# A change to a kernel

A Trainium2 kernel in raw Bass. Each change is traced through the code before it is run; then its result is given, and at the end why.

## The inputs

From the reference program:

~~~python
D_MODEL = 1024
BATCH = 1
SEQ = 256
DEPTH = 2
N_MIXERS = 3
RET_HEADS = 4
RET_QK_DIM = D_MODEL // RET_HEADS
RET_V_DIM = 2 * D_MODEL // RET_HEADS
RET_CHUNK = 256
S5_WIDTH = D_MODEL
S5_GROUP = 16
S5_GROUPS = S5_WIDTH // S5_GROUP
S5_STATE = 64
S5_CHUNK = 1024
S5_DT_MIN = 1e-3
S5_DT_MAX = 1e-1
MOBA_HEADS = 8
MOBA_HEAD_DIM = D_MODEL // MOBA_HEADS
MOBA_BLOCK = 256
MOBA_TOPK = 3
MOBA_Q_CHUNK = 32
D_FF = 3584
N_EXPERTS = 8
TOP_K = 2
MOE_BLOCK = 256
NORM_EPS = 1e-6
NEG_INF = -1e30
kernel_name = 'hybrid_retention_s5_moba_moe_trunk'
~~~

The reference program's inputs, by name, type and shape:

~~~text
x: float32 [1, 256, 1024]
norm_mix: float32 [2, 1024]
norm_ffn: float32 [2, 1024]
norm_final: float32 [1024]
ret_w_in: float32 [1, 1024, 6144]
ret_gn: float32 [1, 2048]
ret_w_out: float32 [1, 2048, 1024]
s5_w_in: float32 [1, 1024, 1024]
s5_a_re: float32 [1, 64, 64]
s5_a_im: float32 [1, 64, 64]
s5_log_step: float32 [1, 64]
s5_b_re: float32 [1, 64, 64, 16]
s5_b_im: float32 [1, 64, 64, 16]
s5_c_re: float32 [1, 64, 16, 64]
s5_c_im: float32 [1, 64, 16, 64]
s5_d: float32 [1, 1024]
s5_w_out: float32 [1, 1024, 2048]
moba_w_in: float32 [0, 1024, 3072]
moba_w_out: float32 [0, 1024, 1024]
ffn_w_gate: float32 [1, 1024, 3584]
ffn_w_up: float32 [1, 1024, 3584]
ffn_w_down: float32 [1, 3584, 1024]
moe_router: float32 [1, 1024, 8]
moe_w_gate: float32 [1, 8, 1024, 3584]
moe_w_up: float32 [1, 8, 1024, 3584]
moe_w_down: float32 [1, 8, 3584, 1024]
~~~

## The kernel

This version passes the check below. Parts that the changes do not touch are left out, as marked.

~~~python
import math
from contextlib import ExitStack
import numpy as np
import concourse.bass as bass
from concourse import mybir
F32 = mybir.dt.float32
F32R = mybir.dt.float32r
I32 = mybir.dt.int32
ALU = mybir.AluOpType
ACT = mybir.ActivationFunctionType
AX_X = mybir.AxisListType.X
P = 128
D = 1024
SEQ = 256
TT = SEQ // P
KT = D // P
EPS = 1e-6
HEADS = 4
# ... lines 19 to 23 left out
FRAME = 64
FRAMES = SEQ // STEP // FRAME
QUARTERS = 4
QPAIRS = PAIRS // QUARTERS
# ... lines 28 to 31 left out
STEPS = FF // FC
FT = FC // P
EXPERTS = 8
SLOTS = P
UNIT = 2048
RAW = 6
SPLIT = 3
AHEAD = 3
FFN_UNITS = 6 * STEPS
RET_U0 = 0
RET_UNITS = 8 * HEADS
FFN_U0 = RET_U0 + RET_UNITS
# ... lines 44 to 46 left out
MOE_U0 = S5_U0 + S5_IN_UNITS + S5_OUT_UNITS
SPARE = 4
SPARE_U0 = MOE_U0 + RAW + AHEAD
C_IDENT = 0
C_EVEN = C_IDENT + P
C_ODD = C_EVEN + 1
C_EPS = C_ODD + 1
C_ZERO = C_EPS + 1
C_FIRST = C_IDENT + P + 8
C_DECAY = C_FIRST
# ... lines 57 to 63 stand in the diff
PI_3 = TWO_PI - PI_1 - PI_2
ROUND = 1.5 * 2 ** 23
PI_F32 = 3.1415925
def constants():
    c = np.zeros((P, C_COLS), np.float32)
    key = np.arange(P)[:, None].astype(np.float64)
    query = np.arange(SEQ)[None, :].astype(np.float64)
    for h in range(HEADS):
        log_gamma = np.log1p(-np.exp2(-5.0 - h))
        decay = np.where(query >= key, np.exp(log_gamma * np.maximum(query - key, 0)), 0)
        c[:, C_DECAY + h * SEQ:C_DECAY + (h + 1) * SEQ] = decay * DK ** -0.5
    c[:, C_IDENT:C_IDENT + P] = np.eye(P)
    c[:, C_IOTA:C_IOTA + P] = np.arange(P)[None, :]
    c[:, C_TRI:C_TRI + P] = np.arange(P)[:, None] < np.arange(P)[None, :]
    c[:, C_ONES:C_ONES + P] = 1
# ... lines 79 to 84 stand in the diff
def ffn_first(s):
    return 0 if s == 0 else 6 * s - 2
def is_first(e):
    return e is None or isinstance(e, int) and e == 0
# ... lines 89 to 92 left out
def trunk(nc, A, consts, out):
    with ExitStack() as ctx:
        def sem(name):
            return ctx.enter_context(nc.semaphore(name))
        base = 16512
        def place(name, shape, dt, offset):
            return nc.alloc_sbuf_tensor_at(name, [P, *shape], dt, offset=base + offset)
# ... lines 100 to 107 stand in the diff
        xt_hi = place("x_transposed_hi", [KT, SEQ], F32R, H_OFF + 16384)
        xt_lo = place("x_transposed_lo", [KT, SEQ], F32R, H_OFF + 24576)
        K_OFF = H_OFF + 32768
        cos_t = place("cos_table", [QUARTERS, QPAIRS * FRAME], F32, K_OFF)
        sin_t = place("sin_table", [QUARTERS, QPAIRS * FRAME], F32, K_OFF + 8192)
        bb = [[place("b_rows_re", [PAIRS, 2 * GROUP_W], F32, K_OFF + 16384),
               place("b_rows_im", [PAIRS, 2 * GROUP_W], F32, K_OFF + 20480)],
              [place("ab_rows_re", [PAIRS, 2 * GROUP_W], F32, K_OFF + 24576),
               place("ab_rows_im", [PAIRS, 2 * GROUP_W], F32, 98304 + 4 * C_DECAY)]]
        W_OFF = K_OFF + 28672
        ht_hi = [place(f"act_transposed_hi{b}", [TT, FT, P], F32R, W_OFF + 4096 * b) for b in range(2)]
        ht_lo = [place(f"act_transposed_lo{b}", [TT, FT, P], F32R, W_OFF + 8192 + 4096 * b) for b in range(2)]
# ... lines 120 to 153 left out
        scan_tmp = place("scan_tmp", [FRAMES, QPAIRS * FRAME], F32, K_OFF + 24576)
        turned = place("turned", [FRAMES, QPAIRS * FRAME], F32, 73728 + 16384)
# ... lines 156 to 158 left out
        glu_gate = place("glu_gate", [TT, 512], F32, W_OFF + 24576)
        glu_out = place("glu_out", [TT, 512], F32, W_OFF + 28672)
        spare = [place(f"weights_spare{i}", [UNIT], F32, offset)
                 for i, offset in enumerate((W_OFF + 24576, W_OFF + 32768, H_OFF + 16384, H_OFF + 24576))]
        gain_row = place("ffn_gain_row", [D], F32, K_OFF)
        hn_t = place("normed_transposed", [KT, SEQ], F32, K_OFF + 4096)
# ... lines 165 to 176 stand in the diff
            small_at[0] += size
            assert small_at[0] <= H_OFF
            return place(name, shape, dt, small_at[0] - size)
        gains = small("gains", [7 * KT])
        g_gn = gains[:, 4 * KT:6 * KT]
        d_skip = gains[:, 6 * KT:7 * KT]
        ssq = small("sum_of_squares", [TT])
        std = small("std", [TT])
        rstd = small("rstd", [TT])
        bn_s = small("bn_stats", [TT, 6])
        bn_a = small("bn_mean_var", [TT, 2])
        hstd = small("head_std", [TT])
# ... lines 189 to 197 left out
        pw_t = small("power_tmp", [2, PAIRS])
        turn_re = small("frame_turn_re", [PAIRS])
        turn_im = small("frame_turn_im", [PAIRS])
        car = small("carry", [2, 2, QPAIRS])
        router = small("router", [KT, EXPERTS])
        logit = small("logits", [TT, EXPERTS])
        top = small("top", [TT, 8])
        r_gt = small("is_above_second", [TT, EXPERTS])
        r_eq = small("is_second", [TT, EXPERTS])
        r_cum = small("count_of_second", [TT, EXPERTS])
        r_n = small("n_above", [TT])
        chosen = small("chosen", [TT, EXPERTS])
# ... lines 210 to 216 stand in the diff
        PS = ctx.enter_context(nc.psum_tensor("PS", [P, 8, 512], F32))
        ident = cst[:, C_IDENT:C_IDENT + P]
        iota = cst[:, C_IOTA:C_IOTA + P]
        tri = cst[:, C_TRI:C_TRI + P]
        ones = cst[:, C_ONES:C_ONES + P]
        eps = cst[:, C_EPS:C_EPS + 1]
# ... lines 223 to 232 left out
        used = sem("units_used")
        x_landed = [sem(f"x_landed{t}") for t in range(TT)]
        c_landed = sem("first_constants_landed")
        c2_landed = sem("constants_landed")
# ... lines 237 to 250 left out
        hn0_ready = sem("normed0_ready")
        hn1_ready = sem("normed1_ready")
# ... lines 253 to 304 left out
        sy_added = sem("s5_y_added")
        gelu_done = sem("gelu_done")
        glu_sig = sem("glu_sigmoid_done")
        glu_read = sem("glu_gate_read")
# ... lines 309 to 316 stand in the diff
        rank_done = sem("rank_done")
        keys_done = sem("keys_done")
        pick_ready = sem("pick_ready")
        pick_g_ready = sem("pick_gated_ready")
        gathered = sem("gathered")
        xg_hi_ready = sem("gathered_hi_ready")
        xg_lo_ready = sem("gathered_lo_ready")
        put_t_done = sem("put_transposed")
        put_ready = sem("put_ready")
        y0_copied = sem("expert_rows0_copied")
        y1_copied = sem("expert_rows1_copied")
        scattered = sem("scattered")
        scatter_added = sem("scatter_added")
# ... lines 330 to 334 left out
        def count(static, e=None, per=0):
            return static if e is None else e * per + static
# ... lines 337 to 373 left out
        def _(sp):
            for t in range(TT):
                sp.dma_start(resid[:, t, :], A["x"][0, t * P:(t + 1) * P, :]).then_inc(x_landed[t], 16)
            sp.dma_start(gain_rows[0:16, :], A["norm_mix"].rearrange("l (k p) -> (l k) p", p=P)).then_inc(g_landed, 16)
            sp.dma_start(gain_rows[16:32, :], A["norm_ffn"].rearrange("l (k p) -> (l k) p", p=P)).then_inc(g_landed, 16)
            sp.dma_start(gain_rows[32:48, :], A["ret_gn"][0].rearrange("(k p) -> k p", p=P)).then_inc(g_landed, 16)
            sp.dma_start(gain_rows[48:56, :], A["s5_d"][0].rearrange("(k p) -> k p", p=P)).then_inc(g_landed, 16)
            def load(n, kt, src, e=None):
                if is_spare(n, e):
                    signal = spare_landed[n - SPARE_U0]
                    if n == SPARE_U0:
                        sp.wait_ge(resid_ready, 3)
                        sp.wait_ge(used, MOE_U0)
                else:
                    signal = landed[ring_number(n, e) % RAW]
                    if n >= RAW:
                        last = n - RAW
                        if is_first(e) and SPARE_U0 <= n and last - SPARE < SPARE_U0:
                            last -= SPARE
# ... lines 393 to 413 stand in the diff
            sp.wait_ge(stored, 16 * TT)
        @block.gpsimd
        def _(pool):
            n_self = [0]
            def link(ins):
                n_self[0] += 1
                ins.then_inc(pool_self, 1)
                pool.wait_ge(pool_self, n_self[0])
            def tt(o, a, b, op):
                link(nc.gpsimd.tensor_tensor(o, a, b, op))
# ... lines 424 to 445 left out
            nc.gpsimd.tensor_tensor(p4[q, :], p4[q, :], p5[q, :], ALU.add).then_inc(den_done, 1)
# ... lines 447 to 527 left out
            pool.wait_ge(used, S5_U0)
# ... lines 529 to 551 left out
            pool.wait_ge(used, S5_U0 + S5_IN_UNITS)
            for qt in range(QUARTERS):
# ... lines 554 to 558 left out
                nc.gpsimd.tensor_tensor(frames(turned[:, :, :]), frames(scan[:, 0]), sin_q, ALU.mult).then_inc(turned_ready, 1)
                if qt < QUARTERS - 1:
                    pool.wait_ge(turned_ready, qt + 1)
                    pool.wait_ge(im_part_ready, qt + 1)
                    x_im = frames(states[qt % 2][:, 1])
                    nc.gpsimd.tensor_tensor(x_im, x_im, frames(turned[:, :, :]), ALU.add).then_inc(st_im_ready, 1)
# ... lines 565 to 574 stand in the diff
            def link(ins):
                n_self[0] += 1
                ins.then_inc(act_self, 1)
                act.wait_ge(act_self, n_self[0])
# ... lines 579 to 585 stand in the diff
                if is_spare(n, e):
                    act.wait_ge(spare_landed[n - SPARE_U0], 16)
                else:
                    r = ring_number(n, e)
                    act.wait_ge(landed[r % RAW], count(16 * (r // RAW + 1), e, 16 * (FFN_UNITS // RAW)))
                if n >= SPLIT:
                    act.wait_ge(used, count(n - SPLIT + 1, e, FFN_UNITS))
                copy(w_hi[:, n % SPLIT, :], raw_unit(n, e)).then_inc(hi_ready, 1)
            def norm_rows(i):
# ... lines 595 to 603 left out
                nc.scalar.activation(hn[:, 0, :], resid[:, 0, :], ACT.Square, accum_out=ssq[:, 0:1]).then_inc(ssq0_done, 1)
# ... lines 605 to 608 left out
                nc.scalar.activation(std[:, :], ssq[:, :], ACT.Sqrt, scale=1.0 / D, bias=eps).then_inc(std_done, 1)
                if i < 3:
                    act.wait_ge(rstd_done, i + 1)
                    nc.scalar.activation(hn[:, 1, :], resid[:, 1, :], ACT.Copy, scale=rstd[:, 1:2]).then_inc(hn1_ready, 1)
            def norm_split(i):
                gain = (gains[:, 0:KT], gains[:, 2 * KT:3 * KT], gains[:, KT:2 * KT])[i]
                act.wait_ge(gains_ready, 1)
                for bank in range(KT // 2):
                    act.wait_ge(xt_done, KT // 2 * i + bank + 1)
                    for j in range(2):
                        kt = 2 * bank + j
# ... lines 620 to 622 left out
            def ffn(u0, s0, tts, e=None, each=None):
                silu_at = {ffn_first(s) + 4: s for s in range(STEPS)}
                evac_at = {7 if s == 0 else 41 if s == STEPS - 1 else 6 * s + 6: s for s in range(STEPS)}
                for i in range(FFN_UNITS):
                    if i in silu_at:
                        s = s0 + silu_at[i]
                        act.wait_ge(used, count(u0 + ffn_first(silu_at[i]) + 2, e, FFN_UNITS))
                        if s:
                            act.wait_ge(mult_done, count(s, e, STEPS))
                        nc.scalar.activation(gated[:, 0:tts, :], PS[:, 0:tts, :], ACT.Silu).then_inc(silu_done, 1)
                    if i in evac_at:
                        s = s0 + evac_at[i]
                        act.wait_ge(act_t_done, count(s + 1, e, STEPS))
# ... lines 636 to 645 left out
            copy(gains[:, :], PS[:, 7, 0:7 * KT]).then_inc(gains_ready, 1)
# ... lines 647 to 657 left out
            for h in range(HEADS):
                f0 = ret_first(h)
                last = RET_UNITS if h == HEADS - 1 else ret_first(h + 1)
                for n in range(f0, last):
# ... lines 662 to 672 left out
                    if n == f0 + 4:
                        act.wait_ge(used, f0 + 2)
                        copy(qk_t[:, :, :, :], PS[:, 0:2, :].rearrange("p a (b c) -> p a b c", b=2)).then_inc(qk_copied, 1)
                    if h and n == f0:
                        act.wait_ge(used, ret_first(h - 1) + 6)
# ... lines 678 to 680 left out
                    if h == 1 and n == f0 + 2:
                        act.wait_ge(par_t, 1)
                        copy(par[:, :, :], PS[:, 4, 0:5 * PAIRS].rearrange("p (a m) -> p a m", a=5)).then_inc(par_ready, 1)
                    if h == HEADS - 1 and n == f0 + 8:
                        act.wait_ge(used, f0 + 6)
# ... lines 686 to 704 left out
            def evac_turned(tables, copied):
                for j, t in enumerate(tables):
                    copy(t[:, :, :], PS[:, 4 + 2 * j:6 + 2 * j, :].rearrange("p a (b c) -> p (a b) c", c=P)).then_inc(copied, 1)
# ... lines 708 to 710 left out
            def copy_u(c):
                act.wait_ge(used, S5_U0 + c + 1)
                copy(u_t[:, 2 * c:2 * c + 2, :], PS[:, U_BANK[c], :].rearrange("p (a b) -> p a b", a=2)).then_inc(u_copied, 1)
# ... lines 714 to 721 left out
            def magnitudes(q):
                c = slice(QPAIRS * q, QPAIRS * (q + 1))
                copy(mag_t[:, q, :, 1:FRAME], mag2[:, c].unsqueeze(2).to_broadcast([P, QPAIRS, FRAME - 1])).then_inc(mag_ready, 1)
                copy(mag_t[:, q, :, 0:1], cst[:, C_ZERO:C_ZERO + 1].unsqueeze(1).to_broadcast([P, QPAIRS, 1])).then_inc(mag_ready, 1)
# ... lines 726 to 739 left out
            for i in range(4):
                r = slice(32 * i, 32 * i + 32)
                copy(direct[r, :, r], PS[r, 7, 0:KT * 32].rearrange("p (k n) -> p k n", k=KT)).then_inc(direct_ready, 1)
            for q in range(1, QUARTERS):
                magnitudes(q)
            for q in range(QUARTERS):
# ... lines 746 to 755 left out
                copy(xt_hi[:, k, :], gelu_t[:, k, :]).then_inc(xhi_ready, 1)
            act.wait_ge(sy_done, QUARTERS)
            split_hi(S5_U0 + 6)
            for n in range(7, S5_IN_UNITS + S5_OUT_UNITS):
                if n == 11:
                    act.wait_ge(used, S5_U0 + 8)
                    nc.scalar.activation(glu_gate[:, :, :], PS[:, 2:4, :], ACT.Sigmoid).then_inc(glu_sig, 1)
                split_hi(S5_U0 + n)
            for i in range(2):
                split_hi(MOE_U0 + i)
            act.wait_ge(used, MOE_U0)
            act.wait_ge(glu_read, 1)
            nc.scalar.activation(glu_gate[:, :, :], PS[:, 6:8, :], ACT.Sigmoid).then_inc(glu_sig, 1)
            norm_rows(3)
# ... lines 770 to 808 stand in the diff
            with act.If(flag > 0):
                experts(1)
            norm_rows(4)
        @block.vector
        def _(dve):
            n_self = [0]
            def link(ins):
                n_self[0] += 1
                ins.then_inc(dve_self, 1)
                dve.wait_ge(dve_self, n_self[0])
            def tt(o, a, b, op):
                return nc.vector.tensor_tensor(o, a, b, op)
            def split_lo(n, e=None):
                dve.wait_ge(hi_ready, count(n + 1, e, FFN_UNITS))
                tt(w_lo[:, n % SPLIT, :], raw_unit(n, e), w_hi[:, n % SPLIT, :].bitcast(F32),
                   ALU.subtract).then_inc(lo_ready, 1)
            def norm_rows(i):
# ... lines 826 to 829 left out
                nc.vector.scalar_tensor_tensor(out=hn[:, 1, :], in0=resid[:, 1, :], scalar=1.0, in1=resid[:, 1, :],
                                               op0=ALU.mult, op1=ALU.mult, accum_out=ssq[:, 1:2]).then_inc(ssq1_done, 1)
# ... lines 832 to 834 left out
                if i < 3:
                    nc.vector.tensor_scalar(hn[:, 0, :], resid[:, 0, :], rstd[:, 0:1], None, ALU.mult).then_inc(hn0_ready, 1)
            def norm_split(i):
                gain = (gains[:, 0:KT], gains[:, 2 * KT:3 * KT], gains[:, KT:2 * KT])[i]
                dve.wait_ge(gains_ready, 1)
                for bank in range(KT // 2):
                    dve.wait_ge(xhi_ready, KT // 2 * i + bank + 1)
                    for j in range(2):
                        kt = 2 * bank + j
# ... lines 844 to 847 left out
            def ffn(u0, s0, tts, e=None, each=None):
                mult_at = {ffn_first(s) + 6: s for s in range(STEPS)}
                evac_at = {7 if s == 0 else 41 if s == STEPS - 1 else 6 * s + 6: s for s in range(STEPS)}
                for i in range(FFN_UNITS):
                    if i in mult_at:
                        s = s0 + mult_at[i]
                        dve.wait_ge(silu_done, count(s + 1, e, STEPS))
                        dve.wait_ge(used, count(u0 + ffn_first(mult_at[i]) + 4, e, FFN_UNITS))
                        if s:
                            dve.wait_ge(act_t_done, count(s, e, STEPS))
                        tt(act_rows[:, 0:tts, :], gated[:, 0:tts, :], PS[:, tts:2 * tts, :], ALU.mult).then_inc(mult_done, 1)
                    if i in evac_at:
                        s = s0 + evac_at[i]
                        dve.wait_ge(act_hi, count(s + 1, e, STEPS))
# ... lines 862 to 880 left out
            def decay(h):
                dve.wait_ge(scores_done, h + 1)
                if h == 0:
                    dve.wait_ge(c2_landed, 16)
                c = C_DECAY + h * SEQ
                tt(scores[:, 0:SEQ], PS[:, 2, 0:SEQ], cst[:, c:c + SEQ], ALU.mult)
                tt(scores[:, SEQ:SEQ + P], PS[:, 2, SEQ:SEQ + P], cst[:, c:c + P], ALU.mult).then_inc(decayed, 1)
# ... lines 888 to 908 left out
            for h in range(HEADS):
                f0 = ret_first(h)
                last = RET_UNITS if h == HEADS - 1 else ret_first(h + 1)
                for n in range(f0, last):
# ... lines 913 to 921 left out
                    if n == f0 + 6 and h:
                        dve.wait_ge(used, f0 + 4)
# ... lines 924 to 930 left out
                if h == 0:
                    dve.wait_ge(used, f0 + 4)
# ... lines 933 to 936 left out
            dve.wait_ge(used, FFN_U0)
# ... lines 938 to 944 left out
            dve.wait_ge(used, S5_U0)
# ... lines 946 to 949 left out
            dve.wait_ge(used, S5_U0 + 2)
# ... lines 951 to 959 left out
            def gelu_lo(q):
                k = slice(2 * q, 2 * q + 2)
                dve.wait_ge(xhi_ready, 3 * (KT // 2) + q + 1)
                tt(xt_lo[:, k, :], gelu_t[:, k, :], xt_hi[:, k, :].bitcast(F32), ALU.subtract).then_inc(xlo_ready, 1)
# ... lines 964 to 970 left out
            dve.wait_ge(used, S5_U0 + 2)
            for q in range(QUARTERS):
# ... lines 973 to 982 left out
                for f in range(FRAMES):
                    first = scan[:, :, f, :].rearrange("p j (m s) -> p j m s", s=FRAME)[:, :, :, 0]
                    if f:
                        last = scan[:, :, f - 1, :].rearrange("p j (m s) -> p j m s", s=FRAME)[:, :, :, FRAME - 1]
# ... lines 987 to 1000 left out
                if q == 0:
                    dve.wait_ge(used, S5_U0 + 3)
                if q == 1:
                    dve.wait_ge(used, S5_U0 + 4)
# ... lines 1005 to 1009 left out
                tt(x_re, x_re, tmp, ALU.subtract).then_inc(st_re_ready, 1)
# ... lines 1011 to 1013 left out
                if q == QUARTERS - 1:
                    tt(x_im, x_im, by_frame(turned[:, :, :]), ALU.add).then_inc(st_im_ready, 1)
# ... lines 1016 to 1035 left out
            for i in range(2):
                split_lo(MOE_U0 + i)
# ... lines 1038 to 1041 left out
            dve.wait_ge(ssq0_done, 4)
            for t, ready in enumerate((hn0_ready, hn1_ready)):
                nc.vector.scalar_tensor_tensor(out=hn[:, t, :], in0=resid[:, t, :], scalar=rstd[:, t:t + 1], in1=gain_row[:, :],
                                               op0=ALU.mult, op1=ALU.mult).then_inc(ready, 1)
# ... lines 1046 to 1054 stand in the diff
                link(nc.vector.max(top[:, t, :], logit[:, t, :]))
            nc.vector.tensor_scalar(neg_top[:, :], top[:, :, 0], -1.0, None, ALU.mult).then_inc(top_done, 1)
            for t in range(TT):
                second = top[:, t, 1:2]
                nc.vector.tensor_scalar(r_gt[:, t, :], logit[:, t, :], second, None, ALU.is_gt)
                link(nc.vector.tensor_scalar(r_eq[:, t, :], logit[:, t, :], second, None, ALU.is_equal))
                nc.vector.tensor_tensor_scan(r_cum[:, t, :], ones[:, 0:EXPERTS], r_eq[:, t, :], 0.0, ALU.mult, ALU.add)
            link(nc.vector.tensor_reduce(r_n[:, :], r_gt[:, :, :], AX_X, ALU.add))
            link(nc.vector.tensor_scalar(r_n[:, :], r_n[:, :], -1.0, 2.0, ALU.mult, ALU.add))
            for t in range(TT):
                link(nc.vector.tensor_scalar(r_cum[:, t, :], r_cum[:, t, :], r_n[:, t:t + 1], None, ALU.is_le))
            link(tt(r_eq[:, :, :], r_eq[:, :, :], r_cum[:, :, :], ALU.mult))
            tt(chosen[:, :, :], r_gt[:, :, :], r_eq[:, :, :], ALU.add).then_inc(chosen_done, 1)
            dve.wait_ge(chosen_done, 1)
            dve.wait_ge(exp_done, TT)
            link(tt(r_exp[:, :, :], r_exp[:, :, :], chosen[:, :, :], ALU.mult))
            link(nc.vector.tensor_reduce(r_n[:, :], r_exp[:, :, :], AX_X, ALU.add))
            link(nc.vector.reciprocal(r_n[:, :], r_n[:, :]))
            for t in range(TT):
                link(nc.vector.tensor_scalar(gate_w[:, t, :], r_exp[:, t, :], r_n[:, t:t + 1], None, ALU.mult))
# ... lines 1075 to 1142 stand in the diff
            dve.wait_ge(fin_landed, 16)
            for t in range(TT):
                nc.vector.scalar_tensor_tensor(out=hn[:, t, :], in0=resid[:, t, :], scalar=rstd[:, t:t + 1],
                                               in1=final_gain[:, :], op0=ALU.mult, op1=ALU.mult).then_inc(out_ready, 1)
        @block.tensor
        def _(pe):
            def mm(o, l, r, start, stop):
                return nc.tensor.matmul(o, l, r, start=start, stop=stop)
            def split_ready(n, e=None):
                pe.wait_ge(lo_ready, count(n + 1, e, FFN_UNITS))
# ... lines 1153 to 1156 left out
            def rows_unit(n, half, banks, x_hi, x_lo, e=None, norm_i=None):
# ... lines 1158 to 1160 left out
                for k in range(4):
                    kt = 4 * half + k
# ... lines 1163 to 1167 left out
                ins.then_inc(used, 1)
            def cols_unit(n, bank, norm_i=None):
# ... lines 1170 to 1181 left out
                ins.then_inc(used, 1)
            def out_unit(n, half, tts, a_hi, a_lo, first, last, e=None):
# ... lines 1184 to 1193 left out
                ins.then_inc(used, 1)
            def transposes(i):
                pe.wait_ge(hn0_ready, i + 1)
                pe.wait_ge(hn1_ready, i + 1)
# ... lines 1198 to 1206 left out
            def x_ready(i, kt):
                if i is not None and kt % 2 == 0:
                    pe.wait_ge(xlo_ready, KT // 2 * i + max(2, kt // 2 + 1))
# ... lines 1210 to 1215 left out
            def ffn(u0, s0, tts, x_hi, x_lo, e=None, after_up0=None, each=None, before_last=None):
                def turn(s):
                    pe.wait_ge(mult_done, count(s0 + s + 1, e, STEPS))
                    turn_rows(up_banks(tts)).then_inc(act_t_done, 1)
                def down(s, half, i):
                    if half == 0:
                        pe.wait_ge(act_lo, count(s0 + s + 1, e, STEPS))
                    out_unit(u0 + i, half, tts, ht_hi[s % 2], ht_lo[s % 2], s == 0, s == STEPS - 1, e)
                for s in range(STEPS):
                    f0 = ffn_first(s)
                    if s0 + s:
                        pe.wait_ge(silu_done, count(s0 + s, e, STEPS))
# ... lines 1228 to 1230 left out
                    if s0 + s:
                        pe.wait_ge(act_lo, count(s0 + s, e, STEPS))
# ... lines 1233 to 1251 left out
            nc.tensor.transpose(PS[:, 7, 0:7 * KT], gain_rows[0:7 * KT, :],
                                cst[0:7 * KT, C_IDENT:C_IDENT + 7 * KT]).then_inc(gains_t, 1)
# ... lines 1254 to 1261 left out
            for h in range(HEADS):
# ... lines 1263 to 1287 left out
                mm(PS[:, 2, :], scores[:, SEQ:SEQ + P], v_rows[:, 1, :], False, True).then_inc(y_done, 1)
# ... lines 1289 to 1377 left out
            for t in range(TT):
                for kt in range(KT):
                    ins = mm(PS[:, 6, t * EXPERTS:(t + 1) * EXPERTS], hn_t[:, kt, t * P:(t + 1) * P], router[:, kt, :],
                             kt == 0, kt == KT - 1)
            ins.then_inc(logits_done, 1)
            pe.wait_ge(chosen_done, 1)
            mm(PS[:, 6, 32:32 + EXPERTS], tri, chosen[:, 0, :], True, True)
            mm(PS[:, 6, 40:40 + EXPERTS], ones, chosen[:, 0, :], True, False)
# ... lines 1386 to 1433 stand in the diff
                experts(1)
_INS = ["x", "norm_mix", "norm_ffn", "norm_final", "ret_w_in", "ret_gn", "ret_w_out", "s5_w_in", "s5_a_re", "s5_a_im",
        "s5_log_step", "s5_b_re", "s5_b_im", "s5_c_re", "s5_c_im", "s5_d", "s5_w_out", "ffn_w_gate", "ffn_w_up",
        "ffn_w_down", "moe_router", "moe_w_gate", "moe_w_up", "moe_w_down"]
def kernel(**inputs):
# ... lines 1439 to 1442 left out
    for name in _INS:
        a = np.ascontiguousarray(inputs[name])
# ... lines 1445 to 1447 left out
    consts = nc.dram_tensor("in_constants", (P, C_COLS), F32, kind="ExternalInput").ap()
# ... lines 1449 to 1452 left out
~~~

## The check

Each version is built for the chip and then run in the instruction-level simulator with its race detector on. The run must end, and the outputs must be finite and agree with the reference within bounds. A version can fail by a data race, a semaphore race, a deadlock, NaN or inf, wrong values, a read of memory that it has not written, or a refusal by the build. The simulator fills memory that was never written with NaN and refuses most reads of bytes that still belong to an earlier tile.

## Change 1, to the kernel above

~~~diff
--- before.py
+++ after.py
@@ -57,7 +57,13 @@
 C_IOTA = C_DECAY + HEADS * SEQ
 C_TRI = C_IOTA + P
 C_ONES = C_TRI + P
-C_COLS = C_ONES + P
+C_FIRST_ROW = C_ONES + P
+C_LOADED = C_FIRST_ROW + TT * EXPERTS
+C_NOTHING = C_LOADED
+C_COLS = C_NOTHING + D
+ROWS = EXPERTS * SLOTS
+DISPATCH_ROWS = 1 + 2 * ROWS
+LAST = EXPERTS - 1
 TWO_PI = 2 * math.pi
 PI_1 = 6.28125
 PI_2 = float(np.float32(round((TWO_PI - PI_1) * 2 ** 21) / 2 ** 21))
@@ -79,6 +85,7 @@
     odd = (np.arange(P) // GROUP_W) % 2
     c[:, C_EVEN], c[:, C_ODD] = 1 - odd, odd
     c[:, C_EPS] = EPS
+    c[:, C_FIRST_ROW:C_LOADED] = SLOTS * np.tile(np.arange(EXPERTS), TT)[None, :]
     return c
 def ret_first(h):
     return 0 if h == 0 else 8 * h - 2
@@ -100,8 +107,8 @@
         raw = place("weights_raw", [RAW, UNIT], F32, 0)
         w_hi = place("weights_hi", [SPLIT, UNIT], F32R, 49152)
         w_lo = place("weights_lo", [SPLIT, UNIT], F32R, 73728)
-        cst = place("constants", [C_COLS], F32, 98304)
-        SMALL = 98304 + 4 * C_COLS
+        cst = place("constants", [C_LOADED], F32, 98304)
+        SMALL = 98304 + 4 * C_LOADED
         H_OFF = SMALL + 5120
         resid = place("residual", [TT, D], F32, H_OFF)
         hn = place("normed_rows", [TT, D], F32, H_OFF + 8192)
@@ -165,12 +172,14 @@
         xg_hi = place("gathered_hi", [KT, SLOTS], F32R, K_OFF + 12288)
         xg_lo = place("gathered_lo", [KT, SLOTS], F32R, K_OFF + 16384)
         y_rows = place("expert_rows", [D], F32, K_OFF + 20480)
-        hn_hi = place("normed_rows_hi", [TT, D], F32R, K_OFF)
-        hn_lo = place("normed_rows_lo", [TT, D], F32R, H_OFF + 8192)
-        pick = place("pick", [TT, SLOTS], F32R, K_OFF + 24576)
+        pick = place("pick", [TT, SLOTS], F32, K_OFF + 24576)
         pick_g = place("pick_gated", [TT, SLOTS], F32, K_OFF + 25600)
         put_g = place("put_gated", [TT, P], F32, K_OFF + 26624)
         final_gain = place("final_gain_row", [D], F32, H_OFF + 16384)
+        slot_rows = place("slot_rows", [D], F32, H_OFF + 20480)
+        back = [[place(f"row_back{t}{j}", [D], F32, W_OFF + 24576 + 8192 * t + 4096 * j) for j in range(2)] for t in range(TT)]
+        to_slots = nc.dram_tensor("rows_by_slot", (DISPATCH_ROWS, D), F32, kind="Internal").ap()
+        from_slots = nc.dram_tensor("results_by_slot", (DISPATCH_ROWS, D), F32, kind="Internal").ap()
         small_at = [SMALL]
         def small(name, shape, dt=F32):
             size = -(-4 * math.prod(shape) // 32) * 32
@@ -210,7 +219,14 @@
         r_exp = small("exp", [TT, EXPERTS])
         neg_top = small("neg_top", [TT])
         gate_w = small("gate_weight", [TT, EXPERTS])
-        key = [small(f"slot_key{b}", [TT, EXPERTS + 1]) for b in range(2)]
+        key = small("slot_key", [TT, EXPERTS])
+        r_second = small("is_in_second_pass", [TT, EXPERTS])
+        row_of = [small(f"row_of_pass{b}", [TT, EXPERTS]) for b in range(2)]
+        pair_sum = small("pair_sum", [TT])
+        pair = small("pair", [3, 2, TT])
+        pair_i = small("pair_index", [3, 2, TT], I32)
+        share = small("share", [2, 2, TT])
+        share_tmp = small("share_tmp", [TT, EXPERTS])
         unused = small("unused", [2])
         most = small("largest_count", [1])
         over = small("over", [1], I32)
@@ -309,8 +325,13 @@
         hnt_done = sem("normed_transposed_done")
         hnt_copied = sem("normed_transposed_copied")
         logits_done = sem("logits_done")
-        hn_hi_ready = sem("normed_rows_hi_ready")
-        hn_lo_ready = sem("normed_rows_lo_ready")
+        nothing_landed = sem("zero_rows_landed")
+        rows_known = sem("row_numbers_ready")
+        rows_sent = sem("rows_sent_to_slots")
+        slots_landed = sem("slot_rows_landed")
+        slots_turned = sem("slot_rows_turned")
+        y_sent = sem("expert_rows_sent")
+        rows_back = sem("rows_back")
         top_done = sem("top_done")
         exp_done = sem("exp_done")
         chosen_done = sem("chosen_done")
@@ -393,21 +414,48 @@
                         sp.wait_ge(lo_ready, count(last + 1, e, FFN_UNITS))
                 sp.dma_start(raw_unit(n, e).rearrange("p (k n) -> p k n", k=kt),
                              src.rearrange("(k p) n -> p k n", p=P)).then_inc(signal, 16)
+            zeros = consts[:, C_NOTHING:C_NOTHING + D]
             for n, (kt, src) in enumerate(static_sources()):
                 load(n, kt, src)
-            def experts(u0):
-                def expert(e):
+                i = n - FFN_U0 - 8
+                if 0 <= i < 2 * EXPERTS:
+                    sp.dma_start(to_slots[1 + i * SLOTS:1 + (i + 1) * SLOTS, :], zeros).then_inc(nothing_landed, 16)
+                if i == 2 * EXPERTS:
+                    sp.dma_start(from_slots[0:1, :], zeros[0:1, :]).then_inc(nothing_landed, 16)
+            def slot_range(p, e):
+                return bass.ds(e * SLOTS + (1 + ROWS * p), SLOTS)
+            def load_slots(p, e):
+                if p or not isinstance(e, int) or e > 1:
+                    sp.wait_ge(slots_turned, count(EXPERTS * p - 1, e, 1))
+                sp.dma_start(slot_rows[:, :], to_slots[slot_range(p, e), :]).then_inc(slots_landed, 16)
+            def send_y(p, e):
+                sp.wait_ge(y0_copied, count(EXPERTS * p + 1, e, 1))
+                sp.wait_ge(y1_copied, count(EXPERTS * p + 1, e, 1))
+                sp.dma_start(from_slots[slot_range(p, e), :], y_rows[:, :]).then_inc(y_sent, 16)
+            def experts(p):
+                u0 = MOE_U0 + p * EXPERTS * FFN_UNITS
+                if p:
+                    load_slots(p, 0)
+                def expert(e, first, last):
                     for i, (kt, src) in enumerate(ffn_sources(
                             A["moe_w_gate"][0, e], A["moe_w_up"][0, e], A["moe_w_down"][0, e])):
+                        if i == 10 and not first:
+                            send_y(p, e - 1)
+                        if i == 24 and not last:
+                            if first and not p:
+                                sp.wait_ge(rows_sent, 16 * 2 * TT)
+                            load_slots(p, e + 1)
                         load(u0 + i, kt, src, e)
-                expert(0)
-                with sp.Fori(1, EXPERTS) as e:
-                    expert(e)
-            experts(MOE_U0)
+                expert(0, True, False)
+                with sp.Fori(1, LAST) as e:
+                    expert(e, False, False)
+                expert(LAST, False, True)
+            experts(0)
             sp.wait_ge(keys_done, 1)
             flag = sp.value_load(over[0:1, 0:1], min_val=0, max_val=1)
             with sp.If(flag > 0):
-                experts(MOE_U0 + EXPERTS * FFN_UNITS)
+                experts(1)
+                send_y(1, LAST)
             for t in range(TT):
                 sp.wait_ge(out_ready, t + 1)
                 sp.dma_start(out[0, t * P:(t + 1) * P, :], hn[:, t, :]).then_inc(stored, 16)
@@ -565,10 +613,30 @@
                     pool.wait_ge(st_im_ready, qt + 1)
             pool.wait_ge(st_im_ready, QUARTERS)
             pool.dma_start(gain_row[:, :], A["norm_ffn"][1:2, :].to_broadcast([P, D])).then_inc(moe_landed, 16)
-            pool.wait_ge(hn_hi_ready, 1)
-            nc.gpsimd.tensor_tensor(hn_lo[:, :, :], hn[:, :, :], hn_hi[:, :, :].bitcast(F32), ALU.subtract).then_inc(hn_lo_ready, 1)
+            pool.wait_ge(hn0_ready, 4)
+            pool.wait_ge(hn1_ready, 4)
+            pool.wait_ge(rows_known, 1)
+            pool.wait_ge(nothing_landed, 16 * (2 * EXPERTS + 1))
+            for t in range(TT):
+                for j in range(2):
+                    pool.indirect_dma_start(to_slots, bass.IndirectOffsetOnAxis(ap=pair_i[:, 0, j, t:t + 1], axis=0),
+                                            hn[:, t, :], None).then_inc(rows_sent, 16)
             pool.wait_ge(lo_ready, SPARE_U0 + SPARE)
             pool.dma_start(final_gain[:, :], A["norm_final"].unsqueeze(0).to_broadcast([P, D])).then_inc(fin_landed, 16)
+            def rows_come_back(p):
+                for t in range(TT):
+                    for j in range(2):
+                        pool.indirect_dma_start(back[t][j][:, :], None, from_slots,
+                                                bass.IndirectOffsetOnAxis(ap=pair_i[:, 1 + p, j, t:t + 1], axis=0)
+                                                ).then_inc(rows_back, 16)
+            pool.wait_ge(y_sent, 16 * LAST)
+            rows_come_back(0)
+            pool.wait_ge(keys_done, 1)
+            flag = pool.value_load(over[0:1, 0:1], min_val=0, max_val=1)
+            with pool.If(flag > 0):
+                pool.wait_ge(y_sent, 16 * (LAST + EXPERTS))
+                pool.wait_ge(scatter_added, 1)
+                rows_come_back(1)
         @block.scalar
         def _(act):
             n_self = [0]
@@ -579,7 +647,7 @@
             def copy(o, i):
                 return nc.scalar.activation(o, i, ACT.Copy)
             act.dma_start(cst[:, 0:C_FIRST], consts[:, 0:C_FIRST]).then_inc(c_landed, 16)
-            act.dma_start(cst[:, C_FIRST:C_COLS], consts[:, C_FIRST:C_COLS]).then_inc(c2_landed, 16)
+            act.dma_start(cst[:, C_FIRST:C_LOADED], consts[:, C_FIRST:C_LOADED]).then_inc(c2_landed, 16)
             def load_sqrt():
                 nc.scalar.activation(unused[:, 0:1], unused[:, 1:2], ACT.Sqrt)
             def split_hi(n, e=None):
@@ -770,39 +838,40 @@
             split_hi(MOE_U0 + 2)
             act.wait_ge(hnt_done, 1)
             copy(hn_t[:, 0:4, :], PS[:, 0:2, :].rearrange("p a (b c) -> p (a b) c", c=SEQ)).then_inc(hnt_copied, 1)
-            act.wait_ge(logits_done, 1)
-            copy(hn_hi[:, :, :], hn[:, :, :]).then_inc(hn_hi_ready, 1)
             act.wait_ge(top_done, 1)
             for t in range(TT):
                 nc.scalar.activation(r_exp[:, t, :], logit[:, t, :], ACT.Exp, bias=neg_top[:, t:t + 1]).then_inc(exp_done, 1)
             def gather_hi(g):
                 act.wait_ge(gathered, g)
                 copy(xg_hi[:, :, :], PS[:, 2:4, :].rearrange("p a (b c) -> p (a b) c", c=SLOTS)).then_inc(xg_hi_ready, 1)
+            def y_out(p, e):
+                act.wait_ge(used, count(MOE_U0 + (p * EXPERTS + 1) * FFN_UNITS, e, FFN_UNITS))
+                if not (isinstance(e, int) and e == 0 and p == 0):
+                    act.wait_ge(y_sent, count(16 * EXPERTS * p - 16 * p, e, 16))
+                copy(y_rows[:, 0:512], PS[:, 4, :]).then_inc(y0_copied, 1)
             def experts(p):
                 u0 = MOE_U0 + p * EXPERTS * FFN_UNITS
-                gather_hi(9 * p + 1)
+                gather_hi(EXPERTS * p + 1)
                 if p:
                     for i in range(AHEAD):
                         split_hi(u0 + i)
-                def expert(e, last):
+                def expert(e, first, last):
                     def each(i):
-                        if i == 2:
-                            act.wait_ge(used, count(u0, e, FFN_UNITS))
-                            copy(y_rows[:, 0:512], PS[:, 4, :]).then_inc(y0_copied, 1)
-                        if i == 19:
-                            act.wait_ge(put_t_done, count(8 * p + 1, e, 1))
+                        if i == 2 and not first:
+                            y_out(p, e - 1)
+                        if i == 19 and last and p == 0:
+                            act.wait_ge(put_t_done, 1)
                             copy(put_g[:, :, :], PS[:, 6, 0:2 * P].rearrange("p (a b) -> p a b", a=2)).then_inc(put_ready, 1)
                     ffn(u0, STEPS * (1 + EXPERTS * p), 1, e, each)
-                    gather_hi(count(9 * p + 2, e, 1))
                     if not last:
+                        gather_hi(count(EXPERTS * p + 2, e, 1))
                         for i in range(AHEAD):
                             split_hi(u0 + FFN_UNITS + i, e)
-                expert(0, False)
-                with act.Fori(1, EXPERTS - 1) as e:
-                    expert(e, False)
-                expert(EXPERTS - 1, True)
-                act.wait_ge(used, u0 + EXPERTS * FFN_UNITS)
-                copy(y_rows[:, 0:512], PS[:, 4, :]).then_inc(y0_copied, 1)
+                expert(0, True, False)
+                with act.Fori(1, LAST) as e:
+                    expert(e, False, False)
+                expert(LAST, False, True)
+                y_out(p, LAST)
             experts(0)
             act.wait_ge(keys_done, 1)
             flag = act.value_load(over[0:1, 0:1], min_val=0, max_val=1)
@@ -1046,9 +1115,6 @@
             split_lo(MOE_U0 + 2)
             dve.wait_ge(hnt_done, 2)
             nc.vector.tensor_copy(hn_t[:, 4:8, :], PS[:, 2:4, :].rearrange("p a (b c) -> p (a b) c", c=SEQ)).then_inc(hnt_copied, 1)
-            nc.vector.memset(PS[:, 4, :], 0.0)
-            nc.vector.memset(PS[:, 5, :], 0.0)
-            nc.vector.memset(put_g[:, :, :], 0.0).then_inc(put_ready, 1)
             dve.wait_ge(logits_done, 1)
             link(nc.vector.tensor_copy(logit[:, :, :], PS[:, 6, 0:TT * EXPERTS].rearrange("p (t e) -> p t e", t=TT)))
             for t in range(TT):
@@ -1075,68 +1141,91 @@
             dve.wait_ge(rank_done, 1)
             link(nc.vector.tensor_scalar(r_cum[:, :, :], PS[:, 6, 32:32 + TT * EXPERTS].rearrange("p (t e) -> p t e", t=TT),
                                          1.0, None, ALU.add))
+            link(tt(r_cum[:, :, :], r_cum[:, :, :], chosen[:, :, :], ALU.mult))
+            link(nc.vector.tensor_scalar(key[:, :, :], r_cum[:, :, :], 1.0, None, ALU.subtract))
+            for t in range(TT):
+                ins = nc.vector.tensor_scalar(pick[:, t, :], iota, key[:, t, 0:1], None, ALU.is_equal)
+            ins.then_inc(pick_ready, 1)
+            first_row = cst[:, C_FIRST_ROW:C_LOADED].rearrange("p (t e) -> p t e", t=TT)
+            def both_choices(i, rows):
+                link(nc.vector.tensor_reduce(pair[:, i, 0, :], rows, AX_X, ALU.max))
+                link(nc.vector.tensor_reduce(pair_sum[:, :], rows, AX_X, ALU.add))
+                link(tt(pair[:, i, 1, :], pair_sum[:, :], pair[:, i, 0, :], ALU.subtract))
+            link(nc.vector.tensor_scalar(r_second[:, :, :], r_cum[:, :, :], float(SLOTS), None, ALU.is_gt))
+            link(tt(r_cum[:, :, :], r_cum[:, :, :], first_row, ALU.add))
+            link(nc.vector.scalar_tensor_tensor(out=r_cum[:, :, :], in0=r_second[:, :, :], scalar=float(ROWS - SLOTS),
+                                                in1=r_cum[:, :, :], op0=ALU.mult, op1=ALU.add))
+            link(tt(r_cum[:, :, :], r_cum[:, :, :], chosen[:, :, :], ALU.mult))
+            both_choices(0, r_cum[:, :, :])
+            nc.vector.tensor_copy(pair_i[:, 0, :, :], pair[:, 0, :, :]).then_inc(rows_known, 1)
+            link(tt(row_of[1][:, :, :], r_cum[:, :, :], r_second[:, :, :], ALU.mult))
+            link(tt(row_of[0][:, :, :], r_cum[:, :, :], row_of[1][:, :, :], ALU.subtract))
+            link(nc.vector.memset(row_of[0][:, :, LAST:EXPERTS], 0.0))
             for b in range(2):
-                link(nc.vector.memset(key[b][:, :, :], -1.0))
-            link(tt(r_cum[:, :, :], r_cum[:, :, :], chosen[:, :, :], ALU.mult))
-            link(nc.vector.tensor_scalar(key[0][:, :, 0:EXPERTS], r_cum[:, :, :], 1.0, None, ALU.subtract))
-            link(nc.vector.tensor_scalar(key[1][:, :, 0:EXPERTS], r_cum[:, :, :], 1.0 + SLOTS, None, ALU.subtract))
+                both_choices(1 + b, row_of[b][:, :, :])
+                for j in range(2):
+                    for t in range(TT):
+                        link(nc.vector.scalar_tensor_tensor(
+                            out=share_tmp[:, t, :], in0=row_of[b][:, t, :], scalar=pair[:, 1 + b, j, t:t + 1],
+                            in1=gate_w[:, t, :], op0=ALU.is_equal, op1=ALU.mult, accum_out=share[:, b, j, t:t + 1]))
+            link(nc.vector.tensor_copy(pair_i[:, 1:3, :, :], pair[:, 1:3, :, :]))
             link(nc.vector.tensor_reduce(most[:, :], PS[:, 6, 64:64 + EXPERTS], AX_X, ALU.max))
             link(nc.vector.tensor_scalar(most[:, :], most[:, :], float(SLOTS), None, ALU.is_gt))
             nc.vector.tensor_copy(over[:, :], most[:, :]).then_inc(keys_done, 1)
             dve.wait_ge(keys_done, 1)
-            def column(e):
-                return slice(e, e + 1) if isinstance(e, int) else bass.ds(e, 1)
-            def make_pick(b, col):
-                for t in range(TT):
-                    ins = nc.vector.tensor_scalar(pick[:, t, :], iota, key[b][:, t, col], None, ALU.is_equal)
-                ins.then_inc(pick_ready, 1)
             def gather_lo(g):
                 dve.wait_ge(xg_hi_ready, g)
                 tt(xg_lo[:, :, :], PS[:, 2:4, :].rearrange("p a (b c) -> p (a b) c", c=SLOTS), xg_hi[:, :, :].bitcast(F32),
                    ALU.subtract).then_inc(xg_lo_ready, 1)
-            def add_scattered(n):
-                dve.wait_ge(scattered, n)
+            def add_scattered():
+                dve.wait_ge(scattered, 1)
                 tt(resid[:, 0, :], resid[:, 0, :], PS[:, 2:4, :].rearrange("p a b -> p (a b)"), ALU.add)
                 tt(resid[:, 1, :], resid[:, 1, :], PS[:, 6:8, :].rearrange("p a b -> p (a b)"), ALU.add).then_inc(scatter_added, 1)
+            def add_back(p, t, j):
+                dve.wait_ge(rows_back, 16 * (4 * p + 2 * t + j + 1))
+                link(nc.vector.scalar_tensor_tensor(out=resid[:, t, :], in0=back[t][j][:, :], scalar=share[:, p, j, t:t + 1],
+                                                    in1=resid[:, t, :], op0=ALU.mult, op1=ALU.add))
+            def y_out(p, e):
+                dve.wait_ge(used, count(MOE_U0 + (p * EXPERTS + 1) * FFN_UNITS, e, FFN_UNITS))
+                if not (isinstance(e, int) and e == 0 and p == 0):
+                    dve.wait_ge(y_sent, count(16 * EXPERTS * p - 16 * p, e, 16))
+                nc.vector.tensor_copy(y_rows[:, 512:1024], PS[:, 5, :]).then_inc(y1_copied, 1)
             def experts(p):
                 u0 = MOE_U0 + p * EXPERTS * FFN_UNITS
-                if p:
-                    nc.vector.memset(put_g[:, :, :], 0.0).then_inc(put_ready, 1)
-                make_pick(p, slice(0, 1))
-                gather_lo(9 * p + 1)
+                gather_lo(EXPERTS * p + 1)
                 if p:
                     for i in range(AHEAD):
                         split_lo(u0 + i)
-                def expert(e, last):
+                def expert(e, first, last):
                     def each(i):
-                        if i == 2:
-                            dve.wait_ge(used, count(u0, e, FFN_UNITS))
-                            nc.vector.tensor_copy(y_rows[:, 512:1024], PS[:, 5, :]).then_inc(y1_copied, 1)
-                            make_pick(p, column(e + 1))
-                        if i == 8:
-                            add_scattered(count(9 * p + 1, e, 1))
-                        if i == 10:
+                        if i == 2 and not first:
+                            y_out(p, e - 1)
+                        if i == 10 and last and p == 0:
                             for t in range(TT):
-                                ins = nc.vector.tensor_scalar(pick_g[:, t, :], iota, key[p][:, t, column(e)],
-                                                              gate_w[:, t, column(e)], ALU.is_equal, ALU.mult)
+                                ins = nc.vector.tensor_scalar(pick_g[:, t, :], iota, key[:, t, LAST:EXPERTS],
+                                                              gate_w[:, t, LAST:EXPERTS], ALU.is_equal, ALU.mult)
                             ins.then_inc(pick_g_ready, 1)
+                        if last and p == 0 and i in (26, 29, 32, 35):
+                            add_back(0, (i - 26) // 6, (i - 26) // 3 % 2)
                     ffn(u0, STEPS * (1 + EXPERTS * p), 1, e, each)
-                    gather_lo(count(9 * p + 2, e, 1))
                     if not last:
+                        gather_lo(count(EXPERTS * p + 2, e, 1))
                         for i in range(AHEAD):
                             split_lo(u0 + FFN_UNITS + i, e)
-                expert(0, False)
-                with dve.Fori(1, EXPERTS - 1) as e:
-                    expert(e, False)
-                expert(EXPERTS - 1, True)
-                dve.wait_ge(used, u0 + EXPERTS * FFN_UNITS)
-                nc.vector.tensor_copy(y_rows[:, 512:1024], PS[:, 5, :]).then_inc(y1_copied, 1)
-                add_scattered(9 * p + 9)
-                dve.wait_ge(scatter_added, 9 * p + 9)
+                expert(0, True, False)
+                with dve.Fori(1, LAST) as e:
+                    expert(e, False, False)
+                expert(LAST, False, True)
+                y_out(p, LAST)
             experts(0)
+            add_scattered()
+            dve.wait_ge(scatter_added, 1)
             flag = dve.value_load(over[0:1, 0:1], min_val=0, max_val=1)
             with dve.If(flag > 0):
                 experts(1)
+                for t in range(TT):
+                    for j in range(2):
+                        add_back(1, t, j)
             nc.vector.memset(ssq[:, :], 0.0).then_inc(resid_ready, 1)
             norm_rows(4)
             dve.wait_ge(ssq0_done, 5)
@@ -1386,48 +1475,58 @@
             mm(PS[:, 6, 40:40 + EXPERTS], tri, chosen[:, 1, :], False, True)
             mm(PS[:, 6, 64:64 + EXPERTS], ones, chosen[:, 0, :], True, False)
             mm(PS[:, 6, 64:64 + EXPERTS], ones, chosen[:, 1, :], False, True).then_inc(rank_done, 1)
-            def gather(n):
-                pe.wait_ge(pick_ready, n)
-                pe.wait_ge(hn_lo_ready, 1)
+            def turned(kt):
+                return PS[:, 2 + kt // 4, kt % 4 * P:(kt % 4 + 1) * P]
+            def gather_first():
+                pe.wait_ge(pick_ready, 1)
                 for kt in range(KT):
                     for t in range(TT):
-                        o = PS[:, 2 + kt // 4, kt % 4 * P:(kt % 4 + 1) * P]
-                        mm(o, hn_hi[:, t, kt * P:(kt + 1) * P], pick[:, t, :], t == 0, False)
-                        ins = mm(o, hn_lo[:, t, kt * P:(kt + 1) * P], pick[:, t, :], False, t == TT - 1)
+                        ins = mm(turned(kt), hn[:, t, kt * P:(kt + 1) * P], pick[:, t, :], t == 0, t == TT - 1)
                 ins.then_inc(gathered, 1)
-            def scatter(n):
-                pe.wait_ge(y0_copied, n)
-                pe.wait_ge(y1_copied, n)
-                pe.wait_ge(put_ready, n)
+            def turn_slots(p, e):
+                pe.wait_ge(slots_landed, count(16 * EXPERTS * p, e, 16))
+                for kt in range(KT):
+                    ins = nc.tensor.transpose(turned(kt), slot_rows[:, kt * P:(kt + 1) * P], ident)
+                    if kt == KT - 2:
+                        ins.then_inc(slots_turned, 1)
+                ins.then_inc(gathered, 1)
+            def scatter():
+                pe.wait_ge(y0_copied, EXPERTS)
+                pe.wait_ge(y1_copied, EXPERTS)
+                pe.wait_ge(put_ready, 1)
                 for t in range(TT):
                     for dh in range(2):
                         ins = mm(PS[:, 2 + 4 * t + dh, :], put_g[:, t, :], y_rows[:, dh * 512:dh * 512 + 512], True, True)
                 ins.then_inc(scattered, 1)
             def experts(p):
                 u0 = MOE_U0 + p * EXPERTS * FFN_UNITS
-                gather(9 * p + 1)
-                def expert(e):
-                    pe.wait_ge(xg_lo_ready, count(9 * p + 1, e, 1))
+                if p == 0:
+                    gather_first()
+                else:
+                    turn_slots(p, 0)
+                def expert(e, last):
+                    pe.wait_ge(xg_lo_ready, count(EXPERTS * p + 1, e, 1))
                     def after_up0():
-                        scatter(count(9 * p + 1, e, 1))
+                        if p or not isinstance(e, int) or e > 0:
+                            pe.wait_ge(y0_copied, count(EXPERTS * p, e, 1))
+                            pe.wait_ge(y1_copied, count(EXPERTS * p, e, 1))
                     def each(s):
-                        if s == 2:
-                            pe.wait_ge(pick_g_ready, count(8 * p + 1, e, 1))
-                            pe.wait_ge(scatter_added, count(9 * p + 1, e, 1))
+                        if s == 2 and last and p == 0:
+                            pe.wait_ge(pick_g_ready, 1)
                             for t in range(TT):
                                 ins = nc.tensor.transpose(PS[:, 6, t * P:(t + 1) * P], pick_g[:, t, :], ident)
                             ins.then_inc(put_t_done, 1)
                     def before_last():
-                        gather(count(9 * p + 2, e, 1))
+                        if not last:
+                            turn_slots(p, e + 1)
                     ffn(u0, STEPS * (1 + EXPERTS * p), 1, xg_hi, xg_lo, e, after_up0, each, before_last)
-                expert(0)
-                with pe.Fori(1, EXPERTS - 1) as e:
-                    expert(e)
-                expert(EXPERTS - 1)
-                pe.wait_ge(xg_lo_ready, 9 * p + 9)
-                scatter(9 * p + 9)
-                pe.wait_ge(scatter_added, 9 * p + 9)
+                expert(0, False)
+                with pe.Fori(1, LAST) as e:
+                    expert(e, False)
+                expert(LAST, True)
             experts(0)
+            scatter()
+            pe.wait_ge(scatter_added, 1)
             pe.wait_ge(keys_done, 1)
             flag = pe.value_load(over[0:1, 0:1], min_val=0, max_val=1)
             with pe.If(flag > 0):
~~~

### Trace

1. Hunks in order.
- Constants gain 16 loaded columns (`C_FIRST_ROW`) and a 1024-column zero area, in DRAM only.
- `cst` and `SMALL` use `C_LOADED`. `hn_hi` and `hn_lo` go, and `pick` becomes F32.
- `slot_rows`, four `back` tiles, DRAM `to_slots` and `from_slots` (2049 rows each) and new small tiles arrive.
- Semaphores `nothing_landed`, `rows_known`, `rows_sent`, `slots_landed`, `slots_turned`, `y_sent` and `rows_back` are added.
- SP zeroes rows, loads slots and sends y. Pool scatters and gathers rows.
- ACT and DVE get `y_out`, and DVE gets row arithmetic and `add_back`.
- PE gets `gather_first`, `turn_slots` and a single `scatter`.

2. Space. `C_LOADED` = 136 + 1024 + 3*128 + 16 = 1560, or 6240 bytes. The end of `back` is 16512 + 98304 + 6240 + 5120 + 32768 + 28672 + 40960 = 228576, below 229376 by 800 bytes. The new small tiles replace 192 bytes by 512. The full small list is left out, so the assert cannot be totalled.

3. Row numbers. For a chosen expert, `r_cum` is rank+1. Rank 0 of expert 3 gives 1+384 = 385, the start of `slot_range(0, 3)`. Rank 128 gives 129+384+896 = 1409 = 1+1024+384, the start of `slot_range(1, 3)`. Max and sum-minus-max give the two rows. With one row in the pass, the second is 0. `share` may then pick up the other expert's gate, but it multiplies `from_slots` row 0, which SP wrote with zeros.

4. Unwritten DRAM? Zero blocks i=0..15 cover rows 1..2048 of `to_slots`, and i=16 writes row 0 of `from_slots`. Pool waits `16 * (2 * EXPERTS + 1)`, the full total of 17 DMAs. Pass 0 sends experts 0..6, and `memset(row_of[0][:, :, LAST:EXPERTS], 0.0)` removes expert 7 from the gathers. Pass 1 sends all eight, so 7+8 = 15 matches `LAST + EXPERTS`.

5. Scatter of rows. Pool waits `hn0_ready` and `hn1_ready` at 4 and `rows_known` at 1. Its four DMAs target distinct rows. SP waits `16 * 2 * TT`, again the full total, before the first `load_slots(0, 1)`.

6. Does `slots_turned` rise too early? It sits on kt=6 while kt=7 still reads `slot_rows[:, 896:1024]`. `load_slots(0, e+1)` at i=24 waits for e turns. SP has by then passed the load of unit 23, which waits on `lo_ready` for unit 17. The split of unit 17 waits on `used` through unit 15 of expert e, issued after that turn. The Trainium skill's TensorE page says matmuls complete in program order, so kt=7 has finished. For `load_slots(1, 0)`, the loads through unit 41 of expert 7 lie behind it as well. No overlap remains.

7. Overlays. `slot_rows` lies over the upper half of spare 2, unit 11 of expert 0. The same `lo_ready` wait for unit 17 means that unit has been read. `back` lies over spares 0 and 1. Its first write waits on seven `y_sent`, long after those units. Pass 1 rewrites `back` only after `scatter_added`, which follows the four `add_back(0, ...)` calls.

8. Counts. `gathered` is 1 after `gather_first`, e+2 after the turn in expert e, and 8 at the end. ACT, DVE and PE use the same numbers. `slots_landed` is 16 for expert 1, 112 for expert 7 and 128 for `turn_slots(1, 0)`. `y_out(0, e)` waits `y_sent` at 16e, and `y_out(1, 0)` waits 112. A new y row is written only after the previous send landed, and each later `load_slots` waits for the `slots_turned` of a turn that itself waited for the previous load, so `y_sent` and `slots_landed` each have one DMA in flight.

9. PSUM. Turns into banks 2 and 3 follow PE's `xg_lo_ready` wait, when ACT and DVE have read the old contents; `turn_slots(1, 0)` also follows PE's `scatter_added` wait, when DVE has read what `scatter` left there. Down writes to 4 and 5 follow the copied waits in `after_up0`: e for pass 0 and 8+e for pass 1. Final `scatter` writes 2, 3, 6 and 7, with `put_ready` closing ACT's read of bank 6. The dropped memsets of 4 and 5 only fed a zero y to the old first scatter. `gather_first` uses fp32 on both operands, and each column group closes before the next starts.

10. Deadlock? In expert 7, DVE reaches `add_back(0, 0, 0)` at i=26. It needs `rows_back`, hence `y_sent` 112, hence SP's i=10 send, hence the y copies at i=2. None needs DVE beyond 26. Pool's earlier `final_gain` wait needs only unit 12 of expert 0. The chain is acyclic.

11. `rows_back`. Pool's `rows_come_back(0)` issues four `indirect_dma_start` calls in a row, each `.then_inc(rows_back, 16)`, with no wait between them. DVE waits `16 * (4 * p + 2 * t + j + 1)`: 16, 32, 48, 64. Can the wait for 16 be met by something other than the first DMA? All four may be in flight. The Trainium skill's DMA page says each of 16 engines posts its own +1, that completion is not ordered between DMAs, and that with two DMAs in flight on one semaphore a threshold can pass before the earlier one has landed. So 16 can consist partly of increments from `back[0][1]`, while `back[0][0]` is still partly unwritten. 

12. Does another line order them? DVE's other waits at i=26 concern `silu_done`, `used`, `hi_ready` and `act_hi`, none of which depends on the row DMAs. Pool does not wait on `rows_back`. Only the last wait, at 64, is a full total. Pass 1 repeats the pattern at 80, 96 and 112. The other shared totals in this change (steps 4 and 5) are waited for in full, and steps 6 and 8 show single DMAs in flight, so `rows_back` alone has partial waits over concurrent increments.

13. Weighing. Arithmetic, overlays, DRAM coverage and PSUM order close on printed lines. The open fault is the `rows_back` wait at 16, 32 or 48, which increments of different DMAs can meet. It lies in the unconditional pass. The stale read of `back` is its consequence and needs a particular timing, whereas the ambiguous wait exists on every schedule. The forecast is a semaphore race, with the reservation that a checker treating one queue's DMAs as finishing in order would let it through.

Verdict before the run: it fails with a semaphore race (chance of passing: 30 in 100).

### Result

The version failed with a semaphore race.

~~~text
SemaphoreRace: DVE (I-4692) waits for semaphore $198 rows_back >= 16, which can be met by Pool (I-1707) (incremented it to 16) and also by Pool (I-1716) (incremented it to 64): on hardware the wait may pass after either.
~~~

## Trying a fix

Steps 11 and 12 found it: DVE (I-4692) waits for `rows_back` >= 16, which Pool (I-1707) or Pool (I-1716) can meet. Each pass needs its full total, 64 then 128. One changed line serves both passes without another semaphore.

~~~diff
--- before.py
+++ after.py
@@ -1183,5 +1183,5 @@
                 tt(resid[:, 1, :], resid[:, 1, :], PS[:, 6:8, :].rearrange("p a b -> p (a b)"), ALU.add).then_inc(scatter_added, 1)
             def add_back(p, t, j):
-                dve.wait_ge(rows_back, 16 * (4 * p + 2 * t + j + 1))
+                dve.wait_ge(rows_back, 16 * 2 * TT * (p + 1))
                 link(nc.vector.scalar_tensor_tensor(out=resid[:, t, :], in0=back[t][j][:, :], scalar=share[:, p, j, t:t + 1],
                                                     in1=resid[:, t, :], op0=ALU.mult, op1=ALU.add))
~~~

All four row DMAs must land before the first `add_back` of a pass. The increments of pass 1 follow `scatter_added`, hence every wait for 64, so none can stand in for a counted one. Pool's four DMAs need nothing from DVE after i=26, so the stricter wait should add no deadlock. Space and semaphores are unchanged. The remaining risk is a second fault hidden behind this message, in the numbers or the left-out lines. Chance of passing: 83 in 100.

The patched version passed the check.

The run shows no ambiguous wait on `rows_back` any longer and no second fault behind it. Its result does not show whether its inputs took the branch `flag > 0`, so for pass 1 the argument rests on the order through `scatter_added`; nothing was run on a chip. The patch cures the fault: it changes what DVE waits for. It gives up an overlap, since `add_back(0, 0, 0)` can no longer start while the other three gathers are in flight. One semaphore per gather would keep that, at the price of three more; no run tested it.

## Why change 1 failed

The deciding rule concerns a wait for at least a count of DMA increments: an increment that it did not count is safe only when ordered after the wait, or after the increments that it counted. The later gathers in a pass are ordered after neither. The Trainium skill's DMA page gives the reason: up to 16 engines finish independently.

Before the change no gathered rows came back by DMA; PE's scatter matmuls brought the results into PSUM.

On a chip, `resid` could thus take in partly stale rows from `back`; that wrong result was not run.

The trace in hindsight. The forecast before the first run was right, and by the right cause. Step 11 decided it, with thresholds that recount correctly, and step 12 rightly singled out the full total of pass 0.

Step 6 is false in "waits on `used` through unit 15". For n = 17, `n - SPLIT + 1` is 15 completed units, so the last is unit 14 in the step's own numbering. Its conclusion stands, since the turn came before that expert's units.

The result settles step 13's reservation: the checker does not treat these DMAs as finishing in order. Step 2 left the small-tile assert open; the program was built and simulated, so it held. Step 12's list of DVE waits at i=26 is wrong as written: by the printed `mult_at` (6, then 6s + 4) and `evac_at` (7, 6s + 6, 41), neither branch runs at i=26, so their waits on `silu_done`, `used` and `act_hi`, like the unlisted one on `act_t_done`, come at other units. Its conclusion stands, since none of these semaphores is raised by the row DMAs.

The pass of the patched version bears out steps 4, 5 and 8 in that the other new DMA semaphores needed no change.

To carry over. When several increments share one semaphore, check for each wait that every increment it does not count is ordered after the wait or after the increments that it counts. Where DMAs in flight together have no such order, wait for their total or give each its own semaphore; a running threshold does not identify which one landed.
